# A change to a kernel

A Trainium2 kernel in raw Bass. Each change is traced through the code before it is run; then its result is given, and at the end why.

## The inputs

From the reference program:

~~~python
D_MODEL = 1024
BATCH = 1
SEQ = 256
DEPTH = 2
MIX_WIDTH = D_MODEL
MLA_HEADS = 8
MLA_V = (MIX_WIDTH // 2) // MLA_HEADS
MLA_NOPE = 64
MLA_ROPE = 32
MLA_Q_LORA = D_MODEL // 4
MLA_KV_LORA = D_MODEL // 8
FOX_HEADS = 8
FOX_HEAD_DIM = (MIX_WIDTH // 2) // FOX_HEADS
FOX_W = FOX_HEADS * FOX_HEAD_DIM
IN_SPLITS = (MLA_Q_LORA, MLA_KV_LORA, MLA_ROPE, FOX_W, FOX_W, FOX_W, FOX_HEADS)
IN_COLS = sum(IN_SPLITS)
Q_BLOCK = 128
ROPE_THETA = 10000.0
D_FF = D_MODEL * 7 // 2
N_EXPERTS = 8
TOP_K = 2
EPS = 1e-6
DEPTH_2 = 1
HEAD_DIM = 64
RWKV_HEADS = 8
RWKV_DIM = RWKV_HEADS * HEAD_DIM
LORA_W = 64
LORA_A = 64
LORA_G = 128
RWKV_COLS = 3 * RWKV_DIM + LORA_W + LORA_A + LORA_G
ATTN_PATTERNS = ((128, 1), (512, 4), (2048, 16))
ATTN_HEADS_PER_GROUP = 4
ATTN_HEADS = ATTN_HEADS_PER_GROUP * len(ATTN_PATTERNS)
ATTN_DIM = ATTN_HEADS * HEAD_DIM
ATTN_COLS = 3 * ATTN_DIM
ATTN_OUT_DIM = ATTN_HEADS_PER_GROUP * HEAD_DIM
ROT_DIM = HEAD_DIM // 4
ROPE_THETA_2 = 500000.0
def setup_inputs(seed=0):
    out = dict(first_inputs(seed))
    for name, value in second_inputs(seed + 1).items():
        if name != "x":
            out[name + "_2"] = value
    return out
def setup_inputs(seed=0):
    import zlib
    import numpy as np
    out = dict(_drawn_inputs(seed))
    spreads = {}
    factors = {'q_norm_g': 3.171,
     'norm1_g_2': 2.999,
     'a_gate0_2': 2.722,
     'gn_w_2': 25.458,
     'gn_b_2': 22.396,
     'q_norm_g_2': 6.99,
     'k_norm_g_2': 8.0,
     'b_merge_2': 6.474,
     'b_router_group_2': 33.715,
     'b_router_expert_2': 38.968,
     'norm2_g_2': 7.449}
    for name, (base, spread) in spreads.items():
        noise = np.random.default_rng([zlib.crc32(name.encode()), seed]).standard_normal(out[name].shape)
        drawn = base * np.exp(spread * noise) if base else spread * noise
        out[name] = jnp.asarray(drawn.astype(out[name].dtype))
    for name, factor in factors.items():
        out[name] = (out[name] * factor).astype(out[name].dtype)
    return out
~~~

## The kernel

This version passes the check below. Parts that the changes do not touch are left out, as marked.

~~~python
import itertools
from contextlib import ExitStack, nullcontext
import numpy as np
import concourse.bass as bass
from concourse import mybir
ALU = mybir.AluOpType
ACT = mybir.ActivationFunctionType
F32 = mybir.dt.float32
I32 = mybir.dt.int32
AX = mybir.AxisListType.X
P = 128
D = 1024
DT = D // P
T = 256
# ... lines 15 to 18 left out
HD = 64
# ... lines 20 to 31 left out
    at, out = 0, {}
# ... lines 33 to 39 left out
    at, out = 0, {}
# ... lines 41 to 58 left out
    def up(self, k=1):
        self.count += k
        return self.sem, k
    def at(self, n):
        return self.sem, n + self.base
# ... lines 64 to 78 left out
class Loads:
    def __init__(self, ring, n, slots=RING, turns=1, order=None):
        assert turns == 1 or n % slots == 0
        self.ring, self.n, self.slots, self.turns = ring, n, slots, turns
# ... lines 83 to 92 left out
        at = turn * self.n + (self.first + j)
# ... lines 94 to 109 left out
    def done(self, j, turn=0):
        return self.ring.used, turn * self.n + (self.first + j + 1)
class Pieces:
# ... lines 113 to 119 left out
        at = self.starts[j % len(self.starts)]
# ... lines 121 to 136 left out
    def head(self, sp):
        for j in range(RING):
            sp.wait_ge(*self.follows.done(j))
            self.load(sp, j)
    def ready(self, eng, j, turn=0):
        at = (self.turned + turn) * (16 * self.per) + 16 * (j // len(self.arrived) + 1)
        eng.wait_ge(self.arrived[j % len(self.arrived)], at)
        return self.place(j)
    def done(self, j, turn=0):
        return self.used, (self.turned + turn) * self.n + (j + 1)
# ... lines 147 to 165 left out
        self.ring = sb("ring", [P, RING, SLOT])
        self.weights = self.new_ring("slot", [self.ring[:, p, :] for p in range(RING)] + [None] * LATE)
        self.used = self.weights.used
        self.xT = sb("x_chan", [P, DT, T])
        self.hT = sb("h_chan", [P, DT, T])
# ... lines 171 to 173 left out
        self.amp = sb("amp", [P, 2, 2, DT])
        self.rstd = sb("rstd", [P, 4, T])
        self.bank = [ctx.enter_context(nc.psum_tensor(f"bank{i}", [P, 512], F32)) for i in range(8)]
# ... lines 177 to 206 left out
    def v(self, name, i=None):
        s = VEC[name]
        if i is None:
            return self.vec[:, s]
        return self.vec[:, s.start + i:s.start + i + 1]
# ... lines 212 to 222 left out
def keep_warm(k, bank, n):
    ident = k.t("ident")
    for _ in range(n):
        k.nc.tensor.matmul(bank[:, 0:P], ident, ident, start=True, stop=True)
def dve_modulation(k, dve, loads, slots, l, c_row, product, link, first=0):
    for j in slots:
        w = loads.ready(dve, j)
        for i in range(2):
# ... lines 231 to 235 left out
            else:
                mul.then_inc(loads.ring.used, 1)
                dve.wait_ge(*loads.done(j))
# ... lines 239 to 246 left out
def stage_setup(k, loads, nxt, side):
# ... lines 248 to 253 left out
    with nc.Block() as block:
        @block.sync
        def _(sp):
# ... lines 257 to 261 left out
            sp.dma_start(k.xT[:, :, :], k.dram["xT"][:, :, :]).then_inc(*x_arrived.up(16))
# ... lines 263 to 293 left out
class Norms:
    def __init__(self, k, square, groups, bank, lead="ones", count=None):
        self.k, self.square, self.groups, self.bank = k, square, groups, bank
        self.sq_ready, self.sum_ready = k.counter("squares_ready"), k.counter("sums_ready")
        self.var_ready, self.root_ready = k.counter("var_ready"), k.counter("root_ready")
    def act_squares(self, act):
        at = 0
# ... lines 301 to 304 left out
        k, at = self.k, 0
# ... lines 306 to 312 left out
    def dve_var(self, dve, eps=EPS):
        k = self.k
        for g, (_, _, width) in enumerate(self.groups):
            dve.wait_ge(*self.sum_ready.at(g + 1))
            k.nc.vector.tensor_scalar(k.rstd[:, g, :], self.bank[g][:, 0:T],
                                      1.0 / width, eps, ALU.mult, ALU.add).then_inc(*k.counter("dve_step").up())
            dve.wait_ge(*k.counter("dve_step").last())
            k.nc.vector.reciprocal(k.rstd[:, g, :], k.rstd[:, g, :]).then_inc(*self.var_ready.up())
# ... lines 321 to 325 left out
class StreamNorm:
    def __init__(self, k, bank):
        self.k, self.bank = k, bank
# ... lines 329 to 331 left out
    def act_square(self, act, i, src, scale=1.0):
# ... lines 333 to 340 left out
    def act_own_square(self, act, i, src):
        if i >= 2:
            act.wait_ge(*self.squares_added.at(max(1, i - 2)))
        self.k.nc.scalar.activation(self.k.rstd[:, 1 + i % 2, :], src, ACT.Square).then_inc(*self.square_ready.up())
    def dve_add(self, dve, i):
# ... lines 346 to 348 left out
        rstd = self.k.rstd
        self.k.nc.vector.tensor_tensor(rstd[:, 3, :], rstd[:, 1 + i % 2, :], rstd[:, 1 if i == 1 else 3, :], ALU.add)\
            .then_inc(*self.squares_added.up())
    def pe_sum_last(self, pe):
        ones, rstd = self.k.t("ones"), self.k.rstd
# ... lines 354 to 364 left out
    def dve_scale(self, dst, amp, signal):
        for t in range(DT):
            self.k.nc.vector.scalar_tensor_tensor(dst[:, t, :], self.k.xT[:, t, :], amp[:, t:t + 1],
                                                  self.k.rstd[:, 0, :], ALU.mult, ALU.mult).then_inc(*signal.up())
# ... lines 369 to 373 left out
class TokenNorm(StreamNorm):
    def pe_sums(self, pe):
        rstd, last = self.k.rstd, 1 + (DT - 1) % 2
# ... lines 377 to 398 left out
def stage_mixer(k, l, loads, nxt, norm, nxt_norm, side=None):
    nc = k.nc
    S = k.counter
    dve_step, act_step = S("dve_step"), S("act_step")
    tile_done, tile_out = S("tile_done"), S("tile_out")
    with ExitStack() as ctx:
# ... lines 405 to 420 left out
        banks, lat_sums = k.bank[1:6], k.bank[0]
# ... lines 422 to 431 left out
        with nc.Block() as block:
            @block.sync
            def _(sp):
# ... lines 435 to 445 left out
                if side is not None:
                    for j in range(2 * side.slots, side.n):
                        side.load(sp, j)
                    for j in range(10, loads.n):
                        sp.wait_ge(*side.done(side.n - side.slots + j - 10))
# ... lines 451 to 461 left out
            def _(pe):
                def product(n):
# ... lines 464 to 466 left out
                    if n >= NB:
                        pe.wait_ge(*tile_out.at(n - NB + 1))
# ... lines 469 to 507 left out
            def _(act):
# ... lines 509 to 515 left out
                for n, (kind, j, i) in enumerate(items):
                    act.wait_ge(*item_done(n))
                    b = banks[n % NB]
                    if kind == "query":
                        a(qm[:, i, :], b[:, 0:T], ACT.Copy, scale=96 ** -0.5).then_inc(*tile_out.up())
                    elif kind == "key":
                        a(km[0:64, i, :], b[0:64, 0:T], ACT.Copy).then_inc(*tile_out.up())
                    elif kind == "value":
                        a(vm[:, i, :], b[:, :], ACT.Copy).then_inc(*tile_out.up())
                    elif j < 2:
                        if n < 3:
                            a(sq[:, n, :], b[:, 0:T], ACT.Square).then_inc(*lat_squares.up())
                        a((cq[:, 0, :], cq[:, 1, :], ckv[:, 0, :], misc[:, :])[n], b[:, 0:T], ACT.Copy)\
                            .then_inc(*tile_out.up())
                    elif j < 8:
                        dst, h0, scale = (qf, 2, HD ** -0.5) if j < 4 else (kf, 6, 1.0)
                        h = 2 * (2 * (j - h0) + i)
                        a(dst[0:64, h, :], b[0:64, 0:T], ACT.Copy, scale=scale)
                        a(dst[0:64, h + 1, :], b[64:128, 0:T], ACT.Copy, scale=scale).then_inc(*tile_out.up())
                    else:
                        half = j - 8
                        a(vf[:, i, half * T:half * T + T], b[:, 0:T], ACT.Copy).then_inc(*tile_out.up())
# ... lines 538 to 541 left out
                    if n == 5:
                        act.wait_ge(*lat_var.at(1))
                        a(k.rstd[:, 0:2, :], k.rstd[:, 0:2, :], ACT.Sqrt).then_inc(*lat_root.up())
                    if n == 7:
                        act.wait_ge(*forget_step.at(1))
                        a(e, e, ACT.Exp, scale=-1.0).then_inc(*act_step.up())
# ... lines 548 to 550 left out
            def _(dve):
# ... lines 552 to 565 left out
                dve.wait_ge(*tile_out.at(4))
# ... lines 567 to 573 left out
                v.reciprocal(k.rstd[:, 0:2, :], k.rstd[:, 0:2, :]).then_inc(*lat_var.up())
# ... lines 575 to 590 left out
                for i in range(5):
                    if i < 4:
                        dve.wait_ge(*tile_out.at(10 + 2 * i))
# ... lines 594 to 609 left out
        def gains(t):
# ... lines 611 to 617 left out
        with nc.Block() as block:
# ... lines 619 to 622 left out
            def _(pe):
                for n in range(DT):
                    if n % 2 == 0:
                        w = slot_tiles(loads.ready(pe, 10 + n // 2))
                    if n >= 4:
                        pe.wait_ge(*S("tile_out").at(n - 3))
# ... lines 629 to 641 left out
            def _(act):
                act.wait_ge(*S("var_ready").at(1))
                nc.scalar.activation(inverse, inverse, ACT.Sqrt).then_inc(*S("lat_root").up())
                for n in range(DT):
                    act.wait_ge(*S("x_out").at(n + 1))
                    nxt_norm.act_own_square(act, n, k.xT[:, n, :])
            @block.vector
            def _(dve):
                v = nc.vector
                link = linker(dve, dve_step)
# ... lines 652 to 655 left out
                for n in range(DT):
                    dve.wait_ge(*(S("tile_done").at(n // 2 + 1) if n % 2 == 0 else loads.done(10 + n // 2)))
                    part, share = parts[n % 2], k.mod[:, l, 16 + n:17 + n]
                    v.tensor_tensor(part, out_banks[n % 4], inverse, ALU.mult).then_inc(*S("tile_out").up())
                    dve.wait_ge(*S("tile_out").last())
                    link(v.scalar_tensor_tensor(k.xT[:, n, :], part[:, 0, :], share, k.xT[:, n, :], ALU.mult, ALU.add))
                    v.scalar_tensor_tensor(k.xT[:, n, :], part[:, 1, :], share, k.xT[:, n, :], ALU.mult, ALU.add)\
                        .then_inc(*S("x_out").up())
# ... lines 664 to 679 left out
def causal_attention(k, kinds, prob, pT, sums, gains, sq, oT):
    nc = k.nc
    S = k.counter
# ... lines 683 to 692 left out
    with nc.Block() as block:
        @block.tensor
        def _(pe):
# ... lines 696 to 732 left out
            for u in range(N):
                if u + 2 < N:
                    scores(u + 2)
                if u == N - 1:
                    keep_warm(k, k.bank[0], 5)
# ... lines 738 to 741 left out
            keep_warm(k, k.bank[0], 4)
        @block.scalar
        def _(act):
# ... lines 745 to 755 left out
            def turned_out(u):
# ... lines 757 to 760 left out
                for kb in range(qb + 1):
                    last = nc.scalar.activation(turned[u % 2][:, kb, :, :],
                                                k.bank[4 + kb][:, :].rearrange("p (h n) -> p h n", h=4), ACT.Copy)
# ... lines 764 to 781 left out
        def _(dve):
            v = nc.vector
            link = linker(dve, S("dve_step"))
# ... lines 785 to 799 left out
            def values_out(u):
# ... lines 801 to 803 left out
                for i in range(2):
                    last = v.tensor_scalar(oT[:, t0 + i, qb * P:(qb + 1) * P], k.bank[6 + u % 2][:, i * P:(i + 1) * P],
                                           gains(t0 + i), None, ALU.mult)
# ... lines 807 to 818 left out
def stage_dense(k, l, loads, nxt, norm, nxt_norm):
    nc = k.nc
    S = k.counter
# ... lines 822 to 824 left out
    with ExitStack() as ctx:
# ... lines 826 to 836 left out
        with nc.Block() as block:
            @block.sync
            def _(sp):
# ... lines 840 to 845 left out
                for j in range(loads.slots, loads.n):
                    loads.load(sp, j)
                    done = j - loads.slots + 1
                    for i in range((done - 1) * 25 // 28, done * 25 // 28):
# ... lines 850 to 856 left out
            def _(act):
                norm.act_root(act)
                norm.act_shift(act, k.hT, k.mod[:, l, 24:32])
                act.wait_ge(*S("small_arrived").at(16))
                nc.scalar.activation(c_row[:, :], c_row[:, :], ACT.Silu).then_inc(*S("act_step").up())
                for c in range(FFN_CHUNKS):
                    act.wait_ge(*loads.done(where["gate", c]))
# ... lines 864 to 867 left out
                nc.scalar.activation(k.rstd[:, 0, 0:1], k.t("eps"), ACT.Sqrt)
                for t in range(DT):
                    act.wait_ge(*S("x_out").at(t + 1))
                    nxt_norm.act_own_square(act, t, k.xT[:, t, :])
            @block.tensor
            def _(pe):
                keep_warm(k, k.bank[7], 8)
                for j, (kind, c) in enumerate(pairs):
# ... lines 876 to 896 left out
                    for f in range(2):
                        for t in range(DT):
                            if j == 0 and f == 0:
                                pe.wait_ge(*S("h_ready").at(t + 1))
                            mm = nc.tensor.matmul(b[:, f * T:(f + 1) * T], w[:, t, f * P:(f + 1) * P], k.hT[:, t, :],
                                                  start=(t == 0), stop=(t == DT - 1))
                    mm.then_inc(k.used, 1)
                keep_warm(k, k.bank[6], 6)
                nxt_norm.pe_sum_last(pe)
                keep_warm(k, k.bank[6], 4)
            @block.vector
            def _(dve):
                link = linker(dve, S("dve_step"))
                norm.dve_inverse(dve, link)
                norm.dve_scale(k.hT, k.amp[:, l, 1, :], norm.scaled)
                for c in range(FFN_CHUNKS):
                    dve.wait_ge(*loads.done(where["up", c]))
                    dve.wait_ge(*silu_done.at(c + 1))
                    if c >= 2:
                        dve.wait_ge(*loads.done(where["down", c - 2]))
# ... lines 917 to 929 left out
                for t in range(DT):
                    dve.wait_ge(*(S("tile_done").at(t // 2 + 1) if t < DT - 2 else loads.done(len(pairs) - 1)))
                    nc.vector.scalar_tensor_tensor(k.xT[:, t, :], k.bank[t // 2][:, (t % 2) * T:(t % 2) * T + T],
                                                   k.mod[:, l, 40 + t:41 + t], k.xT[:, t, :], ALU.mult, ALU.add)\
                        .then_inc(*S("x_out").up())
# ... lines 935 to 937 left out
def stage_route(k, m, norm_gain, shift, norm, loads=None):
    nc = k.nc
    S = k.counter
    E, W, R = m.experts, m.width, m.router_cols
    dve_step, pe_step, act_step = S("dve_step"), S("pe_step"), S("act_step")
# ... lines 943 to 945 left out
    logit_rows = k.rstd[0:R, 1, :]
# ... lines 947 to 949 left out
    with nc.Block() as block:
# ... lines 951 to 956 left out
        def _(act):
            norm.act_root(act)
            if shift is not None:
                norm.act_shift(act, k.hT, shift)
            for n in range(4):
                tok, q = n // 2, n % 2
                act.wait_ge(*S("turn_done").at(n + 1))
                nc.scalar.activation(m.h_tok[:, tok, q * 512:(q + 1) * 512], turn_banks[n][:, :], ACT.Copy)
# ... lines 965 to 970 left out
        def _(pe):
            pe.wait_ge(*S("router_arrived").at(0))
            keep_warm(k, k.bank[7], 8)
            for t in range(DT):
                pe.wait_ge(*S("h_ready").at(t + 1))
                mm = nc.tensor.matmul(k.bank[4][0:R, 0:T], router_w[:, t, :], k.hT[:, t, :], start=(t == 0),
                                      stop=(t == DT - 1))
            mm.then_inc(*S("logits_done").up())
            for n in range(4):
# ... lines 980 to 986 left out
                for i in range(4):
                    mm = nc.tensor.transpose(turn_banks[n][:, i * P:(i + 1) * P],
                                             k.hT[:, 4 * q + i, tok * P:(tok + 1) * P], k.t("ident"))
                mm.then_inc(*S("turn_done").up())
            keep_warm(k, k.bank[5], 10)
# ... lines 992 to 998 left out
            keep_warm(k, k.bank[5], 8)
        @block.vector
        def _(dve):
            link = linker(dve, dve_step)
            v = nc.vector
            norm.dve_inverse(dve, link)
            norm.dve_scale(k.hT, norm_gain, S("h_ready") if shift is None else norm.scaled)
# ... lines 1006 to 1017 left out
                link(v.tensor_reduce(col("at"), idx, AX, ALU.min))
                link(v.tensor_tensor(hot, iota[:, :, 0:n], col("at").broadcast_to([P, TT, n]), ALU.is_equal))
                if rest is not None:
                    link(v.scalar_tensor_tensor(rest, hot, 2 * NEG, src, ALU.mult, ALU.add))
            if m.grouped:
# ... lines 1023 to 1028 left out
                v.tensor_tensor(gl, gl, col("m0").broadcast_to([P, TT, G]), ALU.subtract).then_inc(*dve_step.up())
# ... lines 1030 to 1043 left out
                v.tensor_scalar(col("at"), col("m1"), 0.0, None, ALU.mult).then_inc(*S("logit_step").up())
# ... lines 1045 to 1056 left out
    iota, idx, at = spread(k.t("iota")[:, 0:n], TT), small["idx"][:, :, 0:n], small["at"][:, :, :]
# ... lines 1058 to 1065 left out
class TokenRoute:
    def __init__(self, k, m, norm):
        S = k.counter
# ... lines 1069 to 1074 left out
        self.rows = k.rstd[0:m.router_cols, 1, :]
        self.logits = k.bank[1][:, T:T + TT * m.router_cols]
    def act(self, act):
# ... lines 1078 to 1080 left out
        for n in range(4):
            tok, q = n // 2, n % 2
            act.wait_ge(*self.tok_turned.at(n + 1))
            self.k.nc.scalar.activation(m.h_tok[:, tok, q * 512:(q + 1) * 512], self.turn_banks[n][:, :], ACT.Copy,
                                        scale=m.inverse[:, tok:tok + 1]).then_inc(*self.tok_ready.up())
# ... lines 1086 to 1089 left out
    def pe(self, pe):
# ... lines 1091 to 1097 left out
        for n in range(4):
            tok, q = n // 2, n % 2
            for i in range(4):
                mm = nc.tensor.transpose(self.turn_banks[n][:, i * P:(i + 1) * P],
                                         k.xT[:, 4 * q + i, tok * P:(tok + 1) * P], k.t("ident"))
            mm.then_inc(*self.tok_turned.up())
        keep_warm(k, k.bank[5], 10)
# ... lines 1105 to 1147 left out
        v.tensor_scalar(col["at"], col["m1"], 0.0, None, ALU.mult).then_inc(*self.logit_step.up())
# ... lines 1149 to 1172 left out
def pick_slots(k, m, experts, link):
    W, n = m.width, experts.stop - experts.start
    for t in range(TT):
        own = m.pick[:, t, experts.start * W:experts.stop * W].rearrange("p (e w) -> p e w", e=n)
        last = k.nc.vector.tensor_tensor(own, spread(k.t("iota")[:, 1:W + 1], n), spread_last(m.place[:, t, experts], W),
# ... lines 1178 to 1195 left out
def gate_turns(k, m, pe, t, banks):
    B, batches = m.block, m.experts * m.width // m.block // 4
    pe.wait_ge(*k.counter("mask_ready").at(t + 1))
    for b in range(batches):
        n = t * batches + b
        if n >= len(banks):
            pe.wait_ge(*k.counter("turn_out").at(n - len(banks) + 1))
        for i in range(4):
            mm = k.nc.tensor.transpose(banks[n % len(banks)][0:B, i * P:(i + 1) * P],
                                       m.gated[t][:, (4 * b + i) * B:(4 * b + i + 1) * B], k.t("ident"))
        mm.then_inc(*k.counter("turn_done").up())
def gate_out(k, m, act, t, banks):
    B, batches = m.block, m.experts * m.width // m.block // 4
    for b in range(batches):
        n = t * batches + b
        act.wait_ge(*k.counter("turn_done").at(n + 1))
        k.nc.scalar.activation(m.gate_t[0:B, 4 * b:4 * b + 4, t * P:(t + 1) * P],
                               banks[n % len(banks)][0:B, :].rearrange("p (g n) -> p g n", g=4), ACT.Copy)\
# ... lines 1214 to 1234 left out
class BlockWork:
    def __init__(self, k, m, loads, looped):
        S = k.counter
# ... lines 1238 to 1243 left out
        bank = k.bank
# ... lines 1245 to 1272 left out
    def pe_project(self, pe, g, first, banks, width, depth=range(DT)):
        for t in depth:
            w = self.loads.ready(pe, first + t, g).rearrange("p (i n) -> p i n", i=QUADS)
            for r in range(self.blocks):
                for i in range(QUADS):
                    mm = self.k.nc.tensor.matmul(banks[r][i * TILE:(i + 1) * TILE, 0:width],
# ... lines 1279 to 1325 left out
    def act_expert(self, act, g, gates):
        k, m = self.k, self.m
        for c in range(2):
            act.wait_ge(*self.loads.done(7 + 16 * c, g))
# ... lines 1330 to 1333 left out
            if gates and c == 0:
                act.wait_ge(*k.counter("turn_done").at(1))
                k.nc.scalar.activation(m.gate_t[0:m.width, m.experts - 1, :], self.gate_banks[0][0:m.width, 0:T],
                                       ACT.Copy).then_inc(*k.counter("turn_out").up())
# ... lines 1338 to 1382 left out
    def dve_add_mixed(self, dve, gate):
        k = self.k
        for t, q in itertools.product(range(TT), range(2)):
            dve.wait_ge(*k.counter("rows_turned").at(2 * t + q + 1))
            for i in range(4):
                own = k.xT[:, 4 * q + i, t * P:(t + 1) * P]
                last = k.nc.vector.scalar_tensor_tensor(own, self.gate_banks[q][:, i * P:(i + 1) * P],
# ... lines 1390 to 1396 left out
    def act_sums_out(self, act, g, y_ready):
        if not self.looped and g > 0:
            act.wait_ge(*self.k.counter("sums_stored").at(16 * g))
        act.wait_ge(*self.loads.done(45, g))
        for r, q in itertools.product(range(self.blocks), (2, 3)):
            last = self.k.nc.scalar.activation(self.m.y[r * TILE:(r + 1) * TILE, q * T:(q + 1) * T],
                                               self.sum_bank[r][q * TILE:(q + 1) * TILE, :], ACT.Copy)
        last.then_inc(*y_ready.up())
    def dve_sums_out(self, dve, g, y_ready):
        if not self.looped and g > 0:
            dve.wait_ge(*self.k.counter("sums_stored").at(16 * g))
        dve.wait_ge(*self.loads.done(45, g))
# ... lines 1409 to 1439 left out
    def dve_expert(self, dve, g, last, between=None):
        v, m = self.k.nc.vector, self.m
        for c in range(2):
            if c and between is not None:
                between()
            dve.wait_ge(*self.loads.done(15 + 16 * c, g))
# ... lines 1446 to 1462 left out
    at, over, n = small["l"][:, :, :], small["l2"][:, :, :], small["idx"][:, :, :]
# ... lines 1464 to 1473 left out
def stage_blocks(k, m, loads, head, again, family, residual_gate, nxt_norm):
    nc = k.nc
    S = k.counter
# ... lines 1477 to 1496 left out
    with nc.Block() as block:
        @block.sync
        def _(sp):
# ... lines 1500 to 1505 left out
            with sp.If(fullest > W):
                sp.wait_ge(*loads.done(45, G - 1))
# ... lines 1508 to 1515 left out
        def _(pool):
            pool.wait_ge(*S("rows_placed").at(1))
            for t in range(TT):
                for r in range(2):
                    nc.gpsimd.indirect_dma_start(k.dram["rows"][:, :], bass.IndirectOffsetOnAxis(
# ... lines 1521 to 1526 stand in the diff
                main.pe_gather(pe, 0, half)
            fullest = pe.value_load(m.fullest_int[0:1, 0:1], min_val=0, max_val=T)
            for g in range(G):
                main.pe_expert(pe, g, g == 0, g + 1 == G)
            with pe.If(fullest > W):
# ... lines 1532 to 1550 left out
                for i in range(2):
                    mm = nc.tensor.matmul(tail_bank[q][:, i * T:(i + 1) * T], m.y[:, (2 * q + i) * P:(2 * q + i + 1) * P],
                                          m.gate_t[0:W, G - 1, :], start=True, stop=True)
                mm.then_inc(*main.spread_done.up())
            for t in range(DT):
                pe.wait_ge(*final_ready.at(t + 1))
# ... lines 1557 to 1563 stand in the diff
                main.act_expert(act, g, g == 0)
                if g + 1 < G:
                    main.act_sums_out(act, g, main.y_ready)
                    main.act_store_sums(act, g)
            nc.scalar.activation(k.rstd[:, 0, 0:1], k.t("eps"), ACT.Sqrt)
            fullest = act.value_load(m.fullest_int[0:1, 0:1], min_val=0, max_val=T)
# ... lines 1570 to 1581 left out
            for t in range(DT):
                act.wait_ge(*S("x_out").at(t + 1))
                nxt_norm.act_own_square(act, t, k.xT[:, t, :])
                if t >= 3:
                    act.wait_ge(*final_used.at(t - 2))
                nc.scalar.activation(final_sq[t % 3], k.xT[:, t, :], ACT.Square, scale=k.v("final_g", t))\
                    .then_inc(*final_ready.up())
        @block.vector
        def _(dve):
            v = nc.vector
            link = linker(dve, S("dve_step"))
# ... lines 1593 to 1601 left out
            def add_gated(link):
                for t in range(DT):
                    link(v.scalar_tensor_tensor(k.xT[:, t, :], m.acc[:, t, :], residual_gate[:, t:t + 1],
                                                k.xT[:, t, :], ALU.mult, ALU.add))
# ... lines 1606 to 1614 left out
            more_link = linker(dve, k.counter("dve_step"))
# ... lines 1616 to 1646 left out
            for t in range(DT):
                dve.wait_ge(*main.spread_done.at(t // 2 + 1))
                v.scalar_tensor_tensor(k.xT[:, t, :], tail_bank[t // 2][:, (t % 2) * T:(t % 2 + 1) * T],
                                       residual_gate[:, t:t + 1], k.xT[:, t, :], ALU.mult, ALU.add)\
                    .then_inc(*S("x_out").up())
# ... lines 1652 to 1658 left out
class LaneWork:
    def __init__(self, k, m, loads, looped):
        S = k.counter
# ... lines 1662 to 1670 left out
        bank = k.bank
# ... lines 1672 to 1674 left out
    def at(self, j, g):
        return (j, g) if self.looped else (g * self.per_group + j, 0)
# ... lines 1677 to 1700 left out
    def act_turned(self, act, g):
        act.wait_ge(*self.turn_done.at(g + 1))
        self.k.nc.scalar.activation(self.m.gate_t[:, :], self.turn_bank[:, 0:T], ACT.Copy)\
# ... lines 1704 to 1765 left out
    def act_group(self, act, g):
        act.wait_ge(*self.loads.done(*self.at(self.per_proj - 1, g)))
# ... lines 1768 to 1777 left out
    def dve_group(self, dve, g, last=False):
# ... lines 1779 to 1783 left out
        dve.wait_ge(*self.loads.done(*self.at(self.up_end - 1, g)))
# ... lines 1785 to 1793 left out
    def dve_sum_out(self, dve, g, half):
        dve.wait_ge(*self.loads.done(*self.at(self.up_end + (half + 1) * self.per_half - 1, g)))
        self.k.nc.vector.tensor_copy(self.m.y[:, half * 512:(half + 1) * 512], self.k.bank[half][:, :])\
            .then_inc(*self.y_ready.up())
    def dve_collect(self, dve, g, quarters):
        xT = self.k.xT
        for q in quarters:
            dve.wait_ge(*self.spread_done.at(g * 4 + (q + 1)))
            self.k.nc.vector.tensor_tensor(xT[:, 2 * q:2 * q + 2, :],
                                           self.spread_bank[q % 2][:, :].rearrange("p (t n) -> p t n", t=2),
                                           xT[:, 2 * q:2 * q + 2, :], ALU.add).then_inc(*self.acc_done.up())
def stage_lanes(k, m, loads, again, family, out, route):
    nc = k.nc
    S = k.counter
# ... lines 1808 to 1824 left out
    def write_out(sp, q):
        sp.dma_start(out[:, 2 * q:2 * q + 2, :], k.xT[:, 2 * q:2 * q + 2, :]).then_inc(*S("out").up(16))
    with nc.Block() as block:
        @block.sync
        def _(sp):
# ... lines 1830 to 1834 left out
            with sp.If(fullest > W):
                sp.wait_ge(*loads.done(loads.n - 1))
# ... lines 1837 to 1874 left out
        def _(dve):
            v = nc.vector
            link = linker(dve, S("dve_step"))
# ... lines 1878 to 1895 left out
            more_link = linker(dve, k.counter("dve_step"))
# ... lines 1897 to 1912 left out
class Mixture:
    def __init__(self, k, ctx, name, experts, width, router_name, router_cols, grouped, h_tok=None):
# ... lines 1915 to 1937 left out
        else:
# ... lines 1939 to 1946 left out
            self.chosen_sums = [x[:, :, :].rearrange("p t n -> p (t n)").rearrange("p (t n) -> p t n", t=TT)
                                for x in (k.hT, self.acc)]
            self.silu, self.hidden = sb("silu", [P, blocks, WIDE]), sb("hidden", [P, blocks, WIDE])
            self.turned = sb("turned", [P, blocks, WIDE + NARROW])
            spare = k.hT[:, :, :].rearrange("p t n -> p (t n)")
            own = [spare[:, t * E * width:(t + 1) * E * width] for t in range(2048 // (E * width))]
            self.gated = own[0:TT] if len(own) > 1 else own * TT
def stage_wide_mixture(k, m, gain, shift, loads, nxt, residual_gate, norm, nxt_norm):
    nc = k.nc
    stage_route(k, m, gain, shift, norm)
    def head(sp):
        for j in range(nxt.slots):
            sp.wait_ge(*loads.done(32 + j, m.experts - 1))
            nxt.load(sp, j)
    family = m.name + "_more_"
    ring = k.new_ring(family + "slot", [k.ring[:, p, :] for p in range(RING - 2, RING)])
# ... lines 1963 to 1969 left out
    ring = k.new_ring(family + "slot", [k.ring[:, p, :] for p in range(3)])
    again = []
    for r in range(1, -(-T // m.width)):
        ring.skipped = loads.first + loads.skipped - ring.ordered
# ... lines 1974 to 1980 left out
def stage_hybrid(k, loads, nxt, nxt_norm):
    nc = k.nc
    with ExitStack() as ctx:
        def sb(name, shape, dt=F32):
            return ctx.enter_context(nc.sbuf_tensor(f"hyb_{name}", shape, dt))
        mixed = k.late_mixed.rearrange("p (n t) -> p n t", n=14)
# ... lines 1987 to 1991 left out
        acc = k.hT
# ... lines 1993 to 1999 left out
        rec = Recurrence(k, mixed, g, tab2, flat, whole, v_back)
        hybrid_front(k, loads, rec, gate, qk, v_tok, dilated, tab2, trig)
        hybrid_attention(k, qk, v_tok, dilated, lent, o, fin)
        rec.scan(loads)
        hybrid_merge(k, loads, nxt, rec, o, fin, gate, acc, nxt_norm)
U_TILES = (12, 13, 4, 5, 6, 7, 0, 1, 2, 3, 8, 9, 10, 11)
# ... lines 2006 to 2011 stand in the diff
    mixed, g, v_back = rec.mixed, rec.g, rec.v_back
    r, kx, v_ = mixed[:, 0:4, :], mixed[:, 4:8, :], mixed[:, 8:12, :]
    at, bt, rt, kt = rec.at, rec.bt, rec.rt, rec.kt
    lw, ag, L = (k.ring[:, 5 + i, :].rearrange("p (n t) -> p n t", n=8) for i in range(3))
    sq = k.ring[:, 5:7, :].rearrange("p s n -> p (s n)")[:, 0:3072].rearrange("p (t n) -> p t n", t=12)
    lora = k.ring[:, 12, :]
    kd = k.ring[:, 12, :].rearrange("p (n t) -> p n t", n=8)
    kk = k.ring[:, 13, 0:1024].rearrange("p (n t) -> p n t", n=4)
    tmp = k.ring[:, 13, 1024:2048].rearrange("p (n t) -> p n t", n=4)
    raw = k.ring[:, 9, 0:4 * (T + 2)].rearrange("p (i n) -> p i n", i=4)
# ... lines 2022 to 2031 stand in the diff
    c = float(np.exp(-0.5))
    tile_done, tile_out, mixed_ready = S("tile_done"), S("tile_out"), S("mixed_ready")
    lora_done, lora_out, inputs_ready = S("lora_done"), S("lora_out"), S("inputs_ready")
    g_done, g_out = S("g_done"), S("g_out")
    keys_ready, key_squares, key_sums, key_roots = S("keys_ready"), S("key_squares"), S("key_sums"), S("key_roots")
    log_ready, exp_done, prepared = S("log_ready"), S("exp_done"), S("prepared")
# ... lines 2038 to 2040 left out
    def done(n):
        return tile_done.at(n // 2 + 1) if n % 2 == 0 else loads.done(n // 2)
# ... lines 2043 to 2048 left out
    with nc.Block() as block:
# ... lines 2050 to 2059 left out
        def _(pe):
            def lora_product(i):
# ... lines 2062 to 2064 left out
                nc.tensor.matmul(decay_bank[:, 0:T], lora[0:64, cols], mixed[0:64, 12, :], start=True, stop=True)
                nc.tensor.matmul(gate_bank[:, 0:T], lora[64:128, cols], mixed[64:128, 12, :], start=True,
                                 stop=True).then_inc(*lora_done.up())
            def g_products():
                pe.wait_ge(*S("lora_arrived").at(16))
                pe.wait_ge(*inputs_ready.at(2))
                for i in range(4):
                    mm = nc.tensor.matmul(pair_banks[i // 2][:, i % 2, :], lora[:, 1024 + i * P:1024 + (i + 1) * P],
                                          mixed[:, 13, :], start=True, stop=True)
# ... lines 2074 to 2089 left out
                    pe.wait_ge(*(key_roots.at(1) if j < 2 else bonus_out.at(1) if j < 4 else root_ready.at(j - 3)))
                    nc.tensor.matmul(pair_banks[j % 4], k.t("heads2"), sq[:, pair(j), :], start=True, stop=True)\
                        .then_inc(*sums_ready.up())
            def rot_products(js):
                for j in js:
                    pe.wait_ge(*scaled.at(j + 1))
# ... lines 2096 to 2102 stand in the diff
                b = banks[n % NB]
# ... lines 2104 to 2113 stand in the diff
                mm.then_inc(*(tile_done.up() if n % 2 == 0 else (k.used, 1)))
                if n == 4:
                    g_products()
                if 4 <= n < 12:
                    lora_product(n - 4)
                if n == 10:
# ... lines 2120 to 2129 left out
                    rot_products(range(4, 6))
        @block.scalar
        def _(act):
            a = nc.scalar.activation
            act.wait_ge(*S("var_ready").at(1))
            a(inner, inner, ACT.Sqrt).then_inc(*S("outer_ready").up())
# ... lines 2136 to 2149 stand in the diff
                    half = (n - QK_END) // 2
                    a(v_tok[:, n % 2, half * T:half * T + T], b, ACT.Copy).then_inc(*tile_out.up())
                else:
                    a(gate[:, n - V_END, :], b, ACT.Sigmoid, bias=k.v("b_merge", n - V_END)).then_inc(*tile_out.up())
                if n == 1:
                    act.wait_ge(*S("angle_ready").at(1))
                    a(sin, sin, ACT.Sin)
                    a(cos, cos, ACT.Sin).then_inc(*S("trig_ready").up())
                if n == 2:
                    act.wait_ge(*mixed_ready.at(1))
                    a(mixed[0:64, 12, :], mixed[0:64, 12, :], ACT.Tanh).then_inc(*inputs_ready.up())
                    act.wait_ge(*mixed_ready.at(2))
                    a(mixed[:, 13, :], mixed[:, 13, :], ACT.Sigmoid).then_inc(*inputs_ready.up())
                if n == 4:
                    act.wait_ge(*g_done.at(1))
                    a(g[:, 0:2, :], pair_banks[0], ACT.Copy)
                    a(g[:, 2:4, :], pair_banks[1], ACT.Copy).then_inc(*g_out.up())
# ... lines 2167 to 2179 left out
                if n == 18:
                    act.wait_ge(*log_ready.at(1))
                    a(rt, L, ACT.Exp, scale=-c).then_inc(*exp_done.up())
                if n == 19:
                    a(at, at, ACT.Exp, scale=-c).then_inc(*exp_done.up())
                    a(bt, L, ACT.Exp, scale=c).then_inc(*exp_done.up())
                if n == 26:
                    act.wait_ge(*prepared.at(1))
                    act.wait_ge(*tile_out.at(QK_END))
# ... lines 2189 to 2191 left out
                if n in (29, 30, 31):
                    for j in {29: (0, 1), 30: (2, 3), 31: (4, 5)}[n]:
                        act.wait_ge(*sums_ready.at(j + 1))
                        a(sq[:, pair(j), :], pair_banks[j % 4], ACT.Sqrt, scale=1.0 / HD, bias=k.t("eps"))\
                            .then_inc(*root_ready.up())
        @block.vector
        def _(dve):
            v = nc.vector
            link = linker(dve, S("dve_step"))
            def mix(n):
                i = U_TILES[n]
                dve.wait_ge(*tile_out.at(n + 1))
                link(v.scalar_tensor_tensor(mixed[:, i, :], raw[:, n % 4, 0:T], k.v("mu_prev", i), mixed[:, i, :],
# ... lines 2205 to 2215 stand in the diff
            v.memset(raw[:, :, 0:1], 0.0)
# ... lines 2217 to 2222 stand in the diff
            mix(0)
            mix(1)
            dve.wait_ge(*S("outer_ready").at(2))
            link(v.reciprocal(outer, outer))
            for t in range(DT):
                v.scalar_tensor_tensor(k.xT[:, t, :], k.xT[:, t, :], k.v("final_g", t), outer, ALU.mult, ALU.mult)\
                    .then_inc(*S("dve_step").up())
# ... lines 2230 to 2257 left out
            for t in range(4):
                last = v.scalar_tensor_tensor(tmp[:, t, :], tmp[:, t, :], k.v("r_k", t), r[:, t, :], ALU.mult,
                                              ALU.mult)
            last.then_inc(*bonus_ready.up())
            v.tensor_copy(v_back[:, :, :], v_[:, :, ::-1]).then_inc(*S("dve_step").up())
# ... lines 2263 to 2267 left out
            for d in range(2):
# ... lines 2269 to 2271 left out
                last = v.tensor_tensor(bt[:, s, :], bt[:, s, :], turned(ag[:, s, :], d), ALU.mult)
# ... lines 2273 to 2276 left out
            for i in range(2):
                last = v.tensor_tensor(rec.bonus[:, pair(i), :], pair_banks[2 + i], v_[:, pair(i), :], ALU.mult)
# ... lines 2279 to 2294 left out
def hybrid_attention(k, qk, v_tok, dilated, lent, out, fin):
    nc = k.nc
    S = k.counter
# ... lines 2298 to 2302 left out
    scores_done, scores_out, max_ready = S("tile_done"), S("tile_out"), S("max_ready")
    exp_done, prob_ready = S("exp_done"), S("prob_ready")
    turn_done, turn_out, o_done, o_out = S("turn_done"), S("turn_out"), S("o_done"), S("o_out")
    with nc.Block() as block:
# ... lines 2307 to 2311 left out
        def _(pe):
# ... lines 2313 to 2345 left out
            for i in range(N):
                if i + 2 < N:
                    scores(i + 2)
                if i == 0:
                    keep_warm(k, k.bank[7], 7)
                if i == N - 1:
                    keep_warm(k, k.bank[0], 4)
# ... lines 2353 to 2357 left out
        def _(act):
# ... lines 2359 to 2362 left out
            def turned_out(i):
# ... lines 2364 to 2366 left out
                for b in range(2):
                    last = nc.scalar.activation(pT[i % 2][:, 3 * b:3 * b + 3, :],
                                                k.bank[4 + b][:, 0:3 * P].rearrange("p (i n) -> p i n", i=3),
                                                ACT.Copy)
# ... lines 2371 to 2377 left out
        def _(dve):
            v = nc.vector
            link = linker(dve, S("dve_step"))
# ... lines 2381 to 2414 left out
def hybrid_merge(k, loads, nxt, rec, o, fin, gate, acc, nxt_norm):
    nc = k.nc
    S = k.counter
    y, bonus, g = rec.y, rec.bonus, rec.g
    sq = k.late[:, LATE, 0:4 * T].rearrange("p (n t) -> p n t", n=4)
    inverse, eps = k.rstd[:, 0, :], rec.tab2[:, 0:1]
# ... lines 2421 to 2426 left out
    tile_done, tile_out, merge_done, merge_out = S("tile_done"), S("tile_out"), S("rot_done"), S("gate_out")
    centre_done, squares_ready, sums_ready = S("z_done"), S("squares_ready"), S("sums_ready")
    root_ready, inverse_ready, back_done, y_ready = S("lat_root"), S("var_ready"), S("turn_done"), S("y_final")
    with nc.Block() as block:
        @block.sync
        def _(sp):
# ... lines 2433 to 2440 left out
            sp.wait_ge(*loads.done(ATTN_OUT))
# ... lines 2442 to 2448 left out
            sp.wait_ge(*loads.done(loads.n - 1))
            nxt.load(sp, 19)
        @block.tensor
        def _(pe):
# ... lines 2453 to 2479 left out
            for n in range(DT):
                w = loads.ready(pe, RWKV_OUT + n // 4).rearrange("p (t m) -> p t m", t=4)[
                    :, :, (n % 4) * P:(n % 4) * P + P]
                if n >= 4:
                    pe.wait_ge(*tile_out.at(n - 3))
# ... lines 2485 to 2509 left out
        def _(act):
# ... lines 2511 to 2515 left out
            nc.scalar.activation(inverse, head_sums, ACT.Sqrt, scale=1.0 / HD, bias=eps).then_inc(*root_ready.up())
            for n in range(DT):
                act.wait_ge(*merge_out.at(n + 1))
                nxt_norm.act_own_square(act, n, k.xT[:, n, :])
        @block.vector
        def _(dve):
            v = nc.vector
            link = linker(dve, S("dve_step"))
            def gate_attention(n):
                dve.wait_ge(*(attn_done.at(n + 1) if n < DT - 1 else loads.done(ATTN_OUT)))
# ... lines 2526 to 2528 left out
            for i in range(2):
                dve.wait_ge(*squares_ready.at(i + 1))
                v.tensor_tensor(y[:, pair[i], :], centred[i], g[:, pair[i], :], ALU.mult)\
                    .then_inc(*S("dve_step").up())
# ... lines 2533 to 2547 left out
            for n in range(DT):
                dve.wait_ge(*(tile_done.at(n + 1 - n // 4) if n % 4 < 3 else loads.done(RWKV_OUT + n // 4)))
                v.tensor_tensor(gate[:, n, :], k.bank[n % 4][:, 0:T], gate[:, n, :], ALU.mult)\
                    .then_inc(*tile_out.up())
                dve.wait_ge(*tile_out.last())
                v.tensor_tensor(acc[:, n, :], acc[:, n, :], gate[:, n, :], ALU.add).then_inc(*S("h_ready").up())
            for n in range(DT):
                dve.wait_ge(*(merge_done.at(n // 2 + 1) if n % 2 == 0 else loads.done(MERGE_OUT + n // 2)))
                v.tensor_tensor(k.xT[:, n, :], k.bank[4 + n % 4][:, 0:T], k.xT[:, n, :], ALU.add)\
# ... lines 2557 to 2560 left out
class Recurrence:
    def __init__(self, k, mixed, g, tab2, flat, whole, v_back):
        self.k, self.mixed, self.g, self.tab2, self.flat = k, mixed, g, tab2, flat
        self.whole, self.v_back = whole, v_back
        self.at, self.bt, self.rt, self.kt = (k.ring[:, 8 + i, :].rearrange("p (n t) -> p n t", n=8)
                                              for i in range(4))
        self.y, self.bonus, self.v = mixed[:, 0:4, :], mixed[:, 4:8, :], mixed[:, 8:12, :]
        self.decay_end = k.rstd[:, 0, 0:32].rearrange("p (n c) -> p n c", n=8)
    def scan(self, loads):
        k = self.k
        nc = k.nc
        S = k.counter
# ... lines 2573 to 2580 left out
        state = [k.rstd[:, 2:4, :].rearrange("p s n -> p (s n)").rearrange("p (n t) -> p n t", n=8),
                 self.whole[:, :, :]]
        masks = self.tab2
        at, bt, rt, kt = self.at, self.bt, self.rt, self.kt
        banks = [b[:, :].rearrange("p (n t) -> p n t", n=8) for b in k.bank]
        a_bank, b_bank, c_bank = (banks[0], banks[3]), (banks[1], banks[4]), (banks[2], banks[5])
        row_bank, mask_bank = banks[6], banks[7]
# ... lines 2588 to 2615 left out
        def product(bank, a, b, first=True, last=True):
# ... lines 2617 to 2647 left out
        with nc.Block() as block:
# ... lines 2649 to 2731 left out
            def _(act):
                def copy(dst, bank, signal):
                    nc.scalar.activation(dst, bank, ACT.Copy).then_inc(*signal.up())
# ... lines 2735 to 2769 left out
            def _(dve):
                v = nc.vector
                link = linker(dve, S("dve_step"))
# ... lines 2773 to 2829 left out
def program(nc, dram, out):
    with ExitStack() as ctx:
# ... lines 2832 to 2842 left out
        for name, n, ring, turns in plan:
# ... lines 2844 to 2866 left out
        with ExitStack() as stage:
            m = Mixture(k, stage, "moe1", 8, 96, "router1", 8, False)
            stage_wide_mixture(k, m, k.amp[:, 1, 1, :], k.mod[:, 1, 24:32], wide, loads["hybrid"],
# ... lines 2870 to 2963 left out
def kernel(**inputs):
# ... lines 2965 to 2976 left out
    for name, key in (("final_g", "final_norm_g"), ("norm1", "norm1_g_2"), ("norm2", "norm2_g_2"),
# ... lines 2978 to 3003 left out
        add(np.concatenate([ukv, np.zeros_like(ukv)], axis=1).reshape(1, P, SLOT))
# ... lines 3005 to 3013 left out
    arrays = {
        "stream": stream, "vec": vec, "tab": tables(), "c_row": x["c"].reshape(D),
        "xT": np.ascontiguousarray(x["x"][0].T.reshape(DT, P, T).transpose(1, 0, 2)),
# ... lines 3017 to 3049 left out
~~~

## The check

Each version is built for the chip and then run in the instruction-level simulator with its race detector on. The run must end, and the outputs must be finite and agree with the reference within bounds. A version can fail by a data race, a semaphore race, a deadlock, NaN or inf, wrong values, a read of memory that it has not written, or a refusal by the build. The simulator fills memory that was never written with NaN and refuses most reads of bytes that still belong to an earlier tile.

## Change 1, to the kernel above

~~~diff
--- before.py
+++ after.py
@@ -1521,6 +1521,14 @@
                         ap=m.row_int[:, t, r:r + 1], axis=0), m.h_tok[:, t, :], None)\
                         .then_inc(*S("scattered").up(16))
             main.pool_fetch_sums(pool)
+            gains, plain = k.amp[:, 0, 0, :], k.ring[:, 10, :].rearrange("p (t n) -> p t n", t=DT)
+            nc.gpsimd.tensor_tensor(gains, k.v("final_g"), k.v("norm1"), ALU.mult).then_inc(*S("gains_ready").up())
+            pool.wait_ge(*S("gains_ready").at(1))
+            for t in range(DT):
+                pool.wait_ge(*S("x_out").at(t + 1))
+                nc.gpsimd.tensor_scalar(plain[:, t, :], k.xT[:, t, :], gains[:, t:t + 1], None, ALU.mult)\
+                    .then_inc(*S("plain_ready").up())
+            pool.wait_ge(*S("plain_ready").at(DT))
         @block.tensor
         def _(pe):
             for half in range(2):
@@ -1557,7 +1565,6 @@
                 nc.tensor.matmul(k.bank[1][:, 0:T], k.t("ones"), final_sq[t % 3], start=(t == 0), stop=(t == DT - 1))\
                     .then_inc(*final_used.up())
             nxt_norm.pe_sum_last(pe)
-            keep_warm(k, k.bank[6], 4)
         @block.scalar
         def _(act):
             for g in range(G):
@@ -2006,6 +2013,7 @@
 NU = len(U_TILES)
 QK_END, V_END = NU + 12, NU + 18
 K_READY = 6
+PLAIN = 3
 def hybrid_front(k, loads, rec, gate, qk, v_tok, dilated, tab2, trig):
     nc = k.nc
     S = k.counter
@@ -2022,10 +2030,11 @@
     angle, turns = k.ring[:, 8, 0:T], k.ring[:, 8, T:2 * T]
     cos, sin = trig[:, 0, :], trig[:, 1, :]
     outer, inner = k.rstd[:, 0, :], k.rstd[:, 1, :]
-    gains, own_share = k.rstd[:, 2, 0:DT], k.rstd[:, 2, 16:16 + 14]
+    gains, own_share = k.amp[:, 0, 0, :], k.rstd[:, 2, 16:16 + 14]
+    plain = k.ring[:, 10, :].rearrange("p (t n) -> p t n", t=DT)
     reset = tab2[:, RESET]
     first_sum, second_sum = k.bank[0][:, 0:T], k.bank[1][:, 0:T]
-    banks = k.bank[1:5]
+    banks = [k.bank[i] for i in (2, 3, 4, 1)]
     NB = len(banks)
     decay_bank, gate_bank = k.bank[5], k.bank[6]
     pair_banks = [b[:, :].rearrange("p (t n) -> p t n", t=2) for b in (k.bank[7], k.bank[0], k.bank[5], k.bank[6])]
@@ -2096,7 +2105,6 @@
                     pe.wait_ge(*(root_ready.at(6) if j < 4 else rot_out.at(j - 3)))
                     nc.tensor.matmul(pair_banks[j % 4], k.t("rot2"), qk[:, pair(j), :], start=True, stop=True)\
                         .then_inc(*rot_done.up())
-            keep_warm(k, k.bank[7], 9)
             for n in range(48):
                 if n % 2 == 0:
                     w = slot_tiles(loads.ready(pe, n // 2))
@@ -2104,10 +2112,10 @@
                 if n >= NB:
                     pe.wait_ge(*tile_out.at(n - NB + 1))
                 for t in range(DT):
-                    if n == 0:
+                    if n == PLAIN:
                         pe.wait_ge(*S("h_ready").at(t + 1))
                     m = n % 2
-                    lhsT, rhs = w[:, t, m * P:(m + 1) * P], k.hT[:, t, :]
+                    lhsT, rhs = w[:, t, m * P:(m + 1) * P], (plain if n < PLAIN else k.hT)[:, t, :]
                     if QK_END <= n < V_END:
                         lhsT, rhs = k.hT[:, t, m * P:(m + 1) * P], w[:, t, :]
                     mm = nc.tensor.matmul(b[:, 0:T], lhsT, rhs, start=(t == 0), stop=(t == DT - 1))
@@ -2136,14 +2144,15 @@
             a(outer, first_sum, ACT.Sqrt, scale=1.0 / D, bias=k.t("eps")).then_inc(*S("outer_ready").up())
             act.wait_ge(*S("var_ready").at(2))
             for n in range(48):
-                act.wait_ge(*done(n))
+                act.wait_ge(*(S("plain_out").at(n + 1) if n < PLAIN else done(n)))
                 b = banks[n % NB][:, 0:T]
                 if n < NU:
                     if n >= 4:
                         act.wait_ge(*mixed_ready.at(n - 3))
                     i = U_TILES[n]
-                    a(raw[:, n % 4, 1:T + 1], b, ACT.Copy)
-                    a(mixed[:, i, :], b, ACT.Identity, scale=own_share[:, i:i + 1]).then_inc(*tile_out.up())
+                    if n >= PLAIN:
+                        a(raw[:, n % 4, 1:T + 1], b, ACT.Copy)
+                    a(mixed[:, i, :], raw[:, n, 1:T + 1] if n < PLAIN else b, ACT.Identity, scale=own_share[:, i:i + 1]).then_inc(*tile_out.up())
                 elif n < QK_END:
                     a(qk[:, n - NU, :], b, ACT.Copy).then_inc(*tile_out.up())
                 elif n < V_END:
@@ -2205,11 +2214,14 @@
                                             ALU.mult, ALU.add))
                 v.scalar_tensor_tensor(mixed[:, i, :], raw[:, n % 4, 2:T + 2], k.v("mu_next", i), mixed[:, i, :],
                                        ALU.mult, ALU.add).then_inc(*mixed_ready.up())
-            v.tensor_tensor(gains, k.v("final_g"), k.v("norm1"), ALU.mult).then_inc(*S("dve_step").up())
+            def plain_out(n):
+                dve.wait_ge(*done(n))
+                v.tensor_tensor(raw[:, n, 1:T + 1], banks[n][:, 0:T], inner, ALU.mult).then_inc(*S("plain_out").up())
             link(v.tensor_scalar(inner, first_sum, EPS / D, EPS * EPS, ALU.mult, ALU.add))
             v.scalar_tensor_tensor(inner, second_sum, 1.0 / D, inner, ALU.mult, ALU.add).then_inc(*S("var_ready").up())
             dve.wait_ge(*S("outer_ready").at(1))
             link(v.reciprocal(inner, inner))
+            plain_out(0)
             for t in range(DT):
                 v.scalar_tensor_tensor(k.hT[:, t, :], k.xT[:, t, :], gains[:, t:t + 1], inner, ALU.mult, ALU.mult)\
                     .then_inc(*S("h_ready").up())
@@ -2217,6 +2229,8 @@
             v.memset(raw[:, :, T + 1:T + 2], 0.0)
             link(v.tensor_tensor(own_share, k.v("mu_prev"), k.v("mu_next"), ALU.add))
             v.tensor_scalar(own_share, own_share, -1.0, 1.0, ALU.mult, ALU.add).then_inc(*S("var_ready").up())
+            for n in range(1, PLAIN):
+                plain_out(n)
             dve.wait_ge(*S("small_arrived").at(16))
             dve_angles(k, link, cos, sin, angle, turns, k.t("freq2"))
             v.tensor_copy(angle, cos).then_inc(*S("angle_ready").up())
~~~

### Trace

1. The diff, hunk by hunk.
   - Pool in `stage_blocks`: writes `gains` = `k.amp[:, 0, 0, :]`, then `plain` = `k.ring[:, 10, :]` as 8 tiles of 256. New counters `gains_ready` and `plain_ready`; waits on `x_out`.
   - PE in `stage_blocks`: drops a `keep_warm` on bank 6.
   - New constant `PLAIN = 3`.
   - `hybrid_front` names: `gains` moves from `k.rstd[:, 2, 0:DT]` to amp, `plain` is named, and `banks` goes from 1,2,3,4 to 2,3,4,1.
   - PE: drops `keep_warm` on bank 7; the `h_ready` wait moves from n = 0 to n = 3; tiles 0 to 2 take `plain` as moving operand.
   - ACT: tiles 0 to 2 wait on `plain_out` and read `raw` instead of PSUM.
   - DVE: drops the gains product and adds `plain_out(0)` to `plain_out(2)`.

2. Algebra. Before: `hT = xT * gains * inner`, then a product with the weights. Contraction runs over channels (partitions and t); `inner` depends only on the token, the free index of the output. So the product of `xT * gains` times `inner` per column is the same value. `raw[:, n, 1:T + 1]` gets `banks[n][:, 0:T] * inner`, and ACT forms `mixed` from it with `own_share`. Tiles 0, 1, 2 are all below `NU` = 14, so they take the branch that reads `raw`. Tile 3 has raw index 3 and goes the old way.

3. Are the Pool operands legal and written? `k.v("final_g")` and `k.v("norm1")` are [128, 8] SBUF vectors that the removed DVE line also read. All operands are in SBUF; the Trainium skill forbids Pool only PSUM. `gains[:, t:t + 1]` is a [P, 1] scalar; its writer increments `gains_ready` and Pool waits for 1 before the loop. That also answers the skill's warning that consecutive Pool instructions are no barrier.

4. Is `amp[:, 0, 0, :]` still wanted when Pool overwrites it? Printed readers are `k.amp[:, l, 1, :]` in the dense stage and `k.amp[:, 1, 1, :]` passed to the wide mixture. Index [0, 0] belongs to layer 0's first norm, finished before this block. No printed later read wants the old value.

5. Pool's reads of `xT`. DVE writes tile t with `.then_inc(*S("x_out").up())`; Pool waits for t + 1: first trip 1, middle trip (t = 4) 5, last 8. ACT waits on the same counter with the same values. The next printed write of `xT` is the in-place scaling in `hybrid_front`, in another block, and Pool ends with `pool.wait_ge(*S("plain_ready").at(DT))`, so it leaves only when all eight tiles have landed.

6. Does ring slot 10 still hold weights being read when Pool writes it? `x_out` 1 follows DVE's wait for `spread_done` 1, which PE raises after its whole expert loop and the conditional part. The Trainium skill states that matmuls complete in program order, so every earlier weight read is over. The repeat family uses ring `RING - 2` to `RING - 1`; slot 13 exists by the hybrid's own names, so slot 10 is below 12 and outside it.

7. Can a prefetch of the hybrid's weights land in slot 10? `head(sp)` loads `nxt.slots` tiles during this stage. The hybrid's places are in left-out lines. The printed scratch of `hybrid_front` covers ring 5 to 13: `lw`, `ag`, `L` at 5 to 7, angles at 8, `raw` at 9, `at`, `bt`, `rt`, `kt` at 8 to 11. Nothing printed puts a weight in 10, though the slot map cannot be checked here. The storage of `final_sq` is also left out.

8. Who overwrites `plain` in the hybrid before PE has read it? Slot 10 is `rt`; its printed first write is at ACT n = 18, after `done(18)`, hence after PE tiles 0 to 2. The lora rows are in 12. That reuse is ordered.

9. Bank order. `second_sum` is bank 1 and DVE reads it for `inner`. Under the old order an early tile 0 would overwrite bank 1; now tiles 0, 1, 2 go to banks 2, 3, 4, and tile 3 to bank 1. Tile 3 waits for `h_ready` 1, and DVE produces `h_ready` only after `inner`. `first_sum` in bank 0 is read by DVE, then by ACT after `var_ready` 1; PE touches bank 0 in `g_products` after tile 4, which waits for `tile_out` 1.

10. PSUM reads of the early tiles. `plain_out(0)` waits `tile_done` 1; `plain_out(1)` waits `loads.done(0)`, raised by tile 1; `plain_out(2)` waits `tile_done` 2. DVE alone reads these banks now. Tile 4 returns to bank 2 and waits `tile_out` 1, which ACT raises after `plain_out` 1. Tiles 5 and 6 need `tile_out` 2 and 3 likewise. No collision.

11. `raw` traffic. DVE's write of `raw[:, 0, 1:257]` and the memsets of columns 0 and 257 are disjoint. ACT waits `plain_out` n + 1 before reading. `mix(0)` waits `tile_out` 1, which implies `plain_out` 1, so DVE's own later read is covered by a semaphore. Slot 0 is rewritten by ACT at n = 4 after `mixed_ready` 1.

12. Is there a cycle? PE tiles 0 to 2 wait for weights only. DVE: `inner`, then `plain_out(0)`, `h_ready` 1 to 8, `var_ready` 2, `plain_out(1)`, `plain_out(2)`, angles. ACT: `var_ready` 2, tile 0, tile 1, then `angle_ready`, which needs tile 2 from PE only. `plain_out(2)` does not need ACT's tile 1. At n = 2 ACT waits `mixed_ready` 1 and 2, which need `tile_out` 1 and 2, both already raised. PE tile 3 needs `h_ready` only. No cycle.

13. Removed pieces. Neither `keep_warm` raises a semaphore. The removed gains line raised `dve_step`; `up()` counts while the code is traced, and the `link` calls shown use the running count, so later values follow. `inner` is final after `link(v.reciprocal(inner, inner))` and no printed line rewrites it before `plain_out(2)`.

14. Weighing. Every new read has a writer and a wait. The riskiest access is Pool's write to ring slot 10 while other engines finish the mixture; `pool.wait_ge(*S("x_out").at(t + 1))` closes it against the expert weights, and the hidden placement of the prefetch and of `final_sq` is the remaining doubt. The forecast is that the version passes.

Verdict before the run: it passes the check (chance of passing: 79 in 100).

### Result

The version passed the check. It also gave the right result on a Trainium2 chip.

## Why change 1 passed

A near version failed with a data race:

~~~text
PsumBankConflict: PSUM bank conflict (core 0): DVE READ(bank1) and the earlier PE WRITE(bank1) both use PSUM bank 1, partitions 0-31, and nothing orders them: the earlier instruction is PE instruction #7373 and engine DVE is only synchronized with PE instructions through #7372.
Prior Instruction I-15020 :  PE Matmult wait:S[slot_arrived0]>=112 out=[dt.float32@bank1_set:[[512, 128], [1, 256]]] in=[dt.float32@ring_set+20480:[[28672, 128], [1, 256]], dt.float32@ring_set:[[28672, 128], [1, 128]]] start_tensor_calc=True stop_tensor_calc=False tile_size=(128, 128) tile_position=(0, 0) 
[cut]
~~~

From that version to this one:

~~~diff
--- before.py
+++ after.py
@@ -2035,5 +2035,5 @@
     reset = tab2[:, RESET]
     first_sum, second_sum = k.bank[0][:, 0:T], k.bank[1][:, 0:T]
-    banks = k.bank[1:5]
+    banks = [k.bank[i] for i in (2, 3, 4, 1)]
     NB = len(banks)
     decay_bank, gate_bank = k.bank[5], k.bank[6]
~~~

The change lets tiles 0 to 2 start without `h_ready`, since the wait moves to `if n == PLAIN`. Their matmuls can therefore run while DVE is still forming `inner` from `second_sum`, which is `k.bank[1][:, 0:T]`.

`banks = [k.bank[i] for i in (2, 3, 4, 1)]` keeps this safe. The early tiles write banks 2, 3 and 4; bank 1 goes to tile 3. That tile waits for `h_ready`, which DVE raises after the `second_sum` read, the `outer_ready` wait and the linked reciprocal.

The near version differs only in that line. With `k.bank[1:5]`, tile 0 writes bank 1. The message names a DVE read of bank 1 against a PE write whose operand is `ring_set+20480`. With 2048 elements per slot that is slot 10, `plain`. The DVE instruction is not named; it is likely the `second_sum` read. DVE was synchronized with PE through #7372, the instruction before the matmul.

Before the change, `if n == 0` waited for `h_ready` at tile 0, so `k.bank[1:5]` was protected. The deciding rule is in the PSUM page and the message: PE and DVE may not touch one bank and quadrant unordered. The page says colliding reads mostly return wrong data; the near version has no chip run shown (not run).

The trace in hindsight. The forecast was right. Step 9 decided it: it saw that under the old order "an early tile 0 would overwrite bank 1", the pair the message reports, and closed it with tile 3's `h_ready` wait. Step 7 left the hybrid's prefetch slots and the storage of `final_sq` open on left-out lines, and step 4 rested on printed readers of `amp` only. The pass shows no fault from either in the simulator, and the chip result was right as well. Step 14 ranked the slot 10 write as riskiest, while the near version broke at the bank order.

To carry over. When a wait is moved to a later loop trip so that early matmuls start sooner, list what else that wait ordered, above all PSUM banks that another engine is still reading, and check which bank each early trip writes.
